# A change to a kernel

A Trainium2 kernel in Tile. Each change is traced through the code before it is run; then its result is given, and at the end why.

## The inputs

From the reference program:

~~~python
D_MODEL = 1024
BATCH = 1
SEQ = 2048
DEPTH = 1
DEC_BATCH = 8
DEC_SEQ = 16
PAST_LEN = 1024
CHUNK = 64
D_MIX = D_MODEL
D_POOL = D_MIX // 4
D_GMLP = (D_MIX - D_POOL) // 2
D_CONV = D_MIX - D_POOL - D_GMLP
POOL_WINDOWS = (2, 4, 8, 16)
N_POOL_GROUPS = len(POOL_WINDOWS)
POOL_GROUP = D_POOL // N_POOL_GROUPS
POOL_CTX = max(POOL_WINDOWS) - 1
GMLP_CHUNK = 128
GMLP_HEADS = 4
GMLP_HEAD_DIM = D_GMLP // GMLP_HEADS
CONV_WIDTH = 31
CONV_CTX = CONV_WIDTH - 1
COL_SIZES = (D_POOL, D_POOL, D_GMLP, D_GMLP, D_GMLP, D_CONV, D_CONV, D_CONV)
D_IN = sum(COL_SIZES)
SPLITS = tuple(int(s) for s in np.cumsum(COL_SIZES)[:-1])
ALPHA = (2 * DEPTH) ** 0.25
BETA = (8 * DEPTH) ** -0.25
LN_EPS = 1e-5
kernel_name = 'hybrid_pool_gmlp_conformer_stream_step'
_first_inputs = setup_inputs
_narrow_inputs = setup_inputs
~~~

The reference program's inputs, by name, type and shape:

~~~text
x_prompt: float32 [1, 2048, 1024]
x_sample: float32 [8, 16, 1024]
state_pool: float32 [1, 8, 15, 256]
state_conv: float32 [1, 8, 30, 384]
w_in: float32 [1, 1024, 2816]
pool_w: float32 [1, 4, 64, 64]
pool_scale: float32 [1, 256]
gmlp_ln_g: float32 [1, 384]
gmlp_ln_b: float32 [1, 384]
gmlp_w: float32 [1, 4, 128, 128]
gmlp_b: float32 [1, 4, 128]
conv_w: float32 [1, 31, 384]
conv_b: float32 [1, 384]
conv_ln_g: float32 [1, 384]
conv_ln_b: float32 [1, 384]
conv_pw_w: float32 [1, 384, 384]
conv_pw_b: float32 [1, 384]
w_out: float32 [1, 1024, 1024]
b_out: float32 [1, 1024]
ln_g: float32 [1, 1024]
ln_b: float32 [1, 1024]
~~~

## The kernel

This version passes the check below.

~~~python
import heapq
from contextlib import ExitStack
import concourse.bass as bass
import concourse.tile as tile
from concourse import mybir
from concourse._compat import with_exitstack
from concourse.masks import make_identity
F32 = mybir.dt.float32
F32R = mybir.dt.float32r
AF = mybir.ActivationFunctionType
ALU = mybir.AluOpType
D = 1024
P = 128
KT = D // P
SEQ = 2048
NB, TS = 8, 16
NTILE = SEQ // P + 1
POOLC, CONVC = 15, 30
TAPS = 31
ALPHA = 2.0 ** 0.25
EPS = 1e-5
COL = {"a": 0, "ga": 256, "u": 512, "v": 896, "gb": 1280, "c1": 1664, "c2": 2048, "gc": 2432}
GROUPS = [
    [("c2", 0), ("c1", 0), ("c2", 1)],
    [("c1", 1), ("c2", 2), ("c1", 2)],
    [("ga", 0), ("a", 0)],
    [("ga", 1), ("a", 1)],
    [("v", 0), ("v", 1), ("v", 2)],
    [("gb", 0), ("gb", 1), ("gb", 2)],
    [("u", 0), ("u", 1), ("u", 2)],
    [("gc", 0), ("gc", 1), ("gc", 2)],
]
BLOCKS = [list(range(0, 6)), list(range(6, 12)), list(range(12, 17))]
TMAX = 768
TAILQ = 9
RING, STAGE = 6, 4
START = 6.0
WARM = 8
STEP = 3.9
CST = {}
_n = 0
for _name, _w in [("cb", 3), ("clg", 3), ("clb", 3), ("pwb", 3), ("psc", 2), ("bs", 4), ("bss", 4),
                  ("invw", 2), ("mask", 2), ("cnt", 32), ("cw", 3 * TAPS)]:
    CST[_name] = (_n, _n + _w)
    _n += _w
NCST = _n
def splits(total):
    tiles = total // P
    n = -(-tiles // 3)
    out, t = [], 0
    for i in range(n):
        w = -(-(tiles - t) // (n - i))
        out.append((t * P, w * P))
        t += w
    return out
@with_exitstack
def encoder_kernel(ctx: ExitStack, tc: tile.TileContext, a):
    nc = tc.nc
    PS = bass.MemoryType.PSUM
    const = ctx.enter_context(tc.tile_pool(name="const", bufs=1))
    core = ctx.enter_context(tc.tile_pool(name="core", bufs=1))
    psm = ctx.enter_context(tc.tile_pool(name="psm", bufs=6, space=PS))
    pst = ctx.enter_context(tc.tile_pool(name="pst", bufs=2, space=PS))
    dram = ctx.enter_context(tc.tile_pool(name="dram", bufs=1, space=bass.MemoryType.DRAM))
    ctx.enter_context(tc.manual_schedule())
    class Clock:
        pe = START
        dve = 0.0
        seq = 0
    events, fill = [], []
    def after(us, fn):
        Clock.seq += 1
        heapq.heappush(events, (Clock.pe + us, Clock.seq, fn))
    def run_fill():
        while fill and Clock.dve < Clock.pe - 0:
            fill.pop(0)[1]()
    def drain(tag=None):
        while fill and (tag is None or any(t == tag for t, _ in fill)):
            fill.pop(0)[1]()
    def poll(us):
        Clock.pe += us
        while events and events[0][0] <= Clock.pe:
            heapq.heappop(events)[2]()
        run_fill()
    def flush():
        while events:
            heapq.heappop(events)[2]()
    class Vector:
        def __getattr__(self, name):
            fn = getattr(nc.vector, name)
            def call(*args, **kw):
                size = kw["in_"] if name.startswith("bn") else kw["out"] if "out" in kw else args[0]
                n = 1
                for d in size.shape[1:]:
                    n *= d
                over = 0.13 if name == "scalar_tensor_tensor" else 0.07
                Clock.dve += over + 1 * n / (1920 if name == "tensor_scalar" else 960)
                return fn(*args, **kw)
            return call
    vec = Vector()
    warm = const.tile([P, 1], F32, name="warm")
    nc.vector.memset(warm, 0.0)
    nc.scalar.activation(out=warm, in_=warm, func=AF.Silu)
    mhalf = const.tile([P, 1], F32, name="mhalf")
    nc.gpsimd.memset(mhalf, -0.5)
    ring = {}
    def split(hi, lo, src, then=None):
        nc.scalar.copy(hi, src)
        def low():
            vec.tensor_tensor(out=lo, in0=src, in1=hi.bitcast(F32), op=ALU.subtract)
            if then is not None:
                then()
        if ring.get("ready"):
            after(1.0, low)
        else:
            low()
    def stage():
        return core.tile([P, TMAX], F32, tag="stage", bufs=STAGE, name="stage")
    class Piece:
        def __init__(self, key, src, cols):
            self.key, self.n, self.cols = key, src.shape[1], cols
            self.st = stage()[:, :self.n * cols].rearrange("p (k c) -> p k c", k=self.n)
            nc.sync.dma_start(out=self.st, in_=src)
        def split(self, then=None):
            hi = core.tile([P, 2, 384], F32R, tag="whi", bufs=RING, name="whi")
            lo = core.tile([P, 2, 384], F32R, tag="wlo", bufs=RING, name="wlo")
            split(hi[:, :self.n, :self.cols], lo[:, :self.n, :self.cols], self.st, then)
            ring.setdefault(self.key, []).append((hi, lo))
    def wslice(key, k, c0, n):
        hi, lo = ring[key][k // 2]
        return hi[:, k % 2, c0:c0 + n], lo[:, k % 2, c0:c0 + n]
    def mm3(outs, kdim=KT, hook=None):
        for k in range(kdim):
            for ps, lhs, rhs in outs:
                lh, ll = lhs(k)
                rh, rl = rhs(k)
                nc.tensor.matmul(ps, lh, rh, start=(k == 0), stop=False)
                nc.tensor.matmul(ps, lh, rl, start=False, stop=False)
                nc.tensor.matmul(ps, ll, rh, start=False, stop=(k == kdim - 1))
            if hook is not None:
                hook(k)
            poll(sum(3 * (o[0].shape[-1] / 2400 + 0.0025) for o in outs))
        Clock.dve = max(Clock.dve, Clock.pe)
    gofs = []
    o = 0
    for g in GROUPS:
        gofs.append(o)
        o += len(g) * P * KT
    def w_in(key, g):
        w = len(GROUPS[g]) * P
        v = a["w_in"][:, gofs[g]:gofs[g] + KT * w].rearrange("p (k c) -> p k c", k=KT)
        return [lambda k0=k0: Piece(key, v[:, k0:k0 + 2, :], w) for k0 in range(0, KT, 2)]
    xhi = [None] * (KT // 2)
    xlo = [None] * (KT // 2)
    class XRow:
        def __init__(self, b, k, mid=None):
            self.k, self.T = k, len(BLOCKS[b]) * P
            t0 = BLOCKS[b][0] * P
            self.st = stage()[:, :self.T]
            src = a["xT"][k * P:(k + 1) * P, t0:t0 + self.T]
            if mid is None:
                nc.sync.dma_start(out=self.st, in_=src)
            else:
                nc.sync.dma_start(out=self.st[:, :384], in_=src[:, :384])
                mid()
                nc.sync.dma_start(out=self.st[:, 384:], in_=src[:, 384:])
        def split(self, then=None, halves=False):
            kp, h = divmod(self.k, 2)
            if h == 0:
                xhi[kp] = core.tile([P, 2, TMAX], F32R, tag=f"xhi{kp}", name=f"xhi{kp}")
                xlo[kp] = core.tile([P, 2, TMAX], F32R, tag=f"xlo{kp}", name=f"xlo{kp}")
            for t in (slice(0, 384), slice(384, self.T)) if halves else (slice(0, self.T),):
                split(xhi[kp][:, h, t], xlo[kp][:, h, t], self.st[:, t], then)
    def xslice(k, t0, n):
        return xhi[k // 2][:, k % 2, t0:t0 + n], xlo[k // 2][:, k % 2, t0:t0 + n]
    wz = const.tile([P, 512], mybir.dt.bfloat16, name="wz")
    nc.gpsimd.memset(wz, 0.0)
    wps = pst.tile([P, 512], F32, tag="tr", name="wps")
    for _ in range(WARM):
        nc.tensor.matmul(wps, wz[:, 0:P], wz, start=True, stop=True)
    wg = w_in((0, 0), 0)
    wv = a["w_in"][:, 0:KT * 384].rearrange("p (k c) -> p k c", k=KT)
    w0 = stage().rearrange("p (k c) -> p k c", k=2)
    whi0 = core.tile([P, 2, 384], F32R, tag="whi", bufs=RING, name="whi")
    wlo0 = core.tile([P, 2, 384], F32R, tag="wlo", bufs=RING, name="wlo")
    ring[0, 0] = [(whi0, wlo0)]
    rows = []
    for k in range(2):
        rows.append(XRow(0, k, lambda k=k: nc.sync.dma_start(out=w0[:, k, :], in_=wv[:, k, :])))
    w1 = wg[1]()
    for k in range(2):
        nc.vector.tensor_copy(whi0[:, k, :], w0[:, k, :])
        nc.vector.tensor_tensor(out=wlo0[:, k, :], in0=w0[:, k, :], in1=whi0[:, k, :].bitcast(F32),
                                op=ALU.subtract)
        rows[k].split(halves=True)
    w1.split()
    for k in range(2, KT, 2):
        rows = [XRow(0, k), XRow(0, k + 1)]
        if k < 6:
            w1 = wg[k // 2 + 1]()
        for r in rows:
            r.split()
        if k < 6:
            w1.split()
    cst = const.tile([P, NCST], F32, name="cst")
    nc.sync.dma_start(out=cst, in_=a["cst"])
    def C(name, j=0, n=1):
        return cst[:, CST[name][0] + j:CST[name][0] + j + n]
    ident = const.tile([P, P], F32, name="ident")
    make_identity(nc, ident)
    cw = const.tile([P, 3 * TAPS], F32, name="cw")
    nc.vector.tensor_scalar_mul(cw, C("cw", 0, 3 * TAPS), 0.5)
    cp = ctx.enter_context(tc.tile_pool(name="convp", bufs=1))
    tmp_cm = tc.tile_pool(name="tmp", bufs=1, reuse_waits="tile")
    tmp = tmp_cm.__enter__()
    vg = tmp.tile([P, 384], F32, name="vg")
    vb = tmp.tile([P, 384], F32, name="vb")
    wst = tmp.tile([P, 4, P], F32, name="wst_c")
    wss = tmp.tile([P, 4, P], F32, name="wss_c")
    pw = tmp.tile([P, 2, P], F32, name="poolw")
    nc.gpsimd.memset(wss, 0.0)
    nc.gpsimd.memset(pw, 0.0)
    def load_v():
        nc.sync.dma_start(out=vg, in_=a["gmlp_ln_g"].partition_broadcast(P))
        nc.sync.dma_start(out=vb, in_=a["gmlp_ln_b"].partition_broadcast(P))
        nc.sync.dma_start(out=wst, in_=a["gw"])
    def load_pool():
        for j in range(2):
            for h in range(2):
                r = slice(h * 64, h * 64 + 64)
                nc.sync.dma_start(out=pw[r, j, r], in_=a["pool_w"][2 * j + h])
    def load_small():
        for i in range(NB):
            r = slice(i * TS, (i + 1) * TS)
            nc.sync.dma_start(out=wss[r, :, r], in_=a["gw"][0:TS, :, 0:TS])
    def keep_lower(w):
        nc.gpsimd.affine_select(out=w, in_=w, compare_op=ALU.is_ge, fill=0.0, base=0,
                                pattern=[[0, 4], [1, P]], channel_multiplier=-1)
    after(12, load_pool)
    after(32, load_v)
    after(45, lambda: keep_lower(wst))
    after(130, load_small)
    after(145, lambda: keep_lower(wss))
    mixd = [dram.tile([P, D], F32, name=f"mix{i}") for i in range(NTILE)]
    halo_a = const.tile([P, 2, POOLC], F32, name="halo_a")
    halo_c = const.tile([P, 3, CONVC], F32, name="halo_c")
    nc.gpsimd.memset(halo_a, 0.0)
    nc.gpsimd.memset(halo_c, 0.0)
    exts = cp.tile([P, 3, NB, CONVC + TS], F32, name="cexts")
    aexts = tmp.tile([P, 2, NB, POOLC + TS], F32, name="aexts")
    def load_states():
        for j in range(3):
            nc.sync.dma_start(out=exts[:, j, :, 0:CONVC], in_=a["state_conv"][j * P:(j + 1) * P])
        for j in range(2):
            nc.sync.dma_start(out=aexts[:, j, :, 0:POOLC], in_=a["state_pool"][j * P:(j + 1) * P])
    def double_states():
        nc.gpsimd.tensor_scalar(exts[:, :, :, 0:CONVC], exts[:, :, :, 0:CONVC], 2.0, 0.0,
                                op0=ALU.mult, op1=ALU.add)
    after(240, load_states)
    after(255, double_states)
    def stats(src, npiece, nm, then):
        st = const.tile([P, npiece, 6], F32, tag=f"st{npiece}", bufs=4, name=nm + "st")
        for i in range(npiece):
            vec.bn_stats(out=st[:, i, :], in_=src(i))
        mv = const.tile([P, 2], F32, tag="mv", bufs=4, name=nm + "mv")
        vec.bn_aggr(out=mv, in_=st.rearrange("p a b -> p (a b)"))
        def rest():
            r = rstd(mv, nm)
            after(1.2, lambda: then(*r))
        after(1.0, rest)
    def rstd(mv, nm):
        rs = const.tile([P, 1], F32, tag="rs", bufs=4, name=nm + "rs")
        nc.gpsimd.tensor_scalar(rs, mv[:, 1:2], 1.0, EPS, op0=ALU.mult, op1=ALU.add)
        nc.gpsimd.tensor_tensor(out=rs, in0=rs, in1=mhalf, op=ALU.pow)
        nm_ = const.tile([P, 1], F32, tag="nm", bufs=4, name=nm + "nm")
        nc.gpsimd.tensor_scalar(nm_, mv[:, 0:1], rs, -1.0, op0=ALU.mult, op1=ALU.mult)
        return rs, nm_
    def normalise(out, src, rs, nm_):
        nc.scalar.activation(out=out, in_=src, func=AF.Identity, scale=rs, bias=nm_)
    pwhi = const.tile([P, 3, 384], F32R, name="pwhi")
    pwlo = const.tile([P, 3, 384], F32R, name="pwlo")
    def load_pw():
        st = [stage()[:, :384] for _ in range(3)]
        for k in range(3):
            nc.sync.dma_start(out=st[k], in_=a["conv_pw_w"][k * P:(k + 1) * P, :])
        for k in range(3):
            split(pwhi[:, k, :], pwlo[:, k, :], st[k])
    conv_state = {}
    def prompt_width(b):
        return min(len(BLOCKS[b]), SEQ // P - BLOCKS[b][0]) * P
    def c_in(b, todo, wkey, hook=None):
        T, Tp = len(BLOCKS[b]) * P, prompt_width(b)
        runs, pss = [], {}
        for what, j, c0 in todo:
            if what == "c2":
                drain(j)
                ext = cp.tile([P, CONVC + TMAX], F32, tag=f"cext{j}", name=f"cext{j}")
                conv_state[(b, "ext", j)] = ext
                nc.gpsimd.tensor_copy(ext[:, 0:CONVC], halo_c[:, j, :])
            for t0, n in splits(T):
                ps = psm.tile([P, 512], F32, tag="mm", name="ps_c")
                pss[(what, j, t0)] = ps
                runs.append((ps[:, :n], lambda k, c0=c0: wslice(wkey, k, c0, P),
                             lambda k, t0=t0, n=n: xslice(k, t0, n)))
        if len(todo) > 1:
            mm3(runs)
        for what, j, c0 in todo:
            ext = conv_state[(b, "ext", j)]
            for t0, n in splits(T):
                if len(todo) == 1:
                    mm3([runs.pop(0)], hook=hook if t0 > 0 else None)
                ps = pss[(what, j, t0)]
                m = max(min(n, Tp - t0), 0)
                pieces = []
                if m > 0:
                    pieces.append((ext[:, CONVC + t0:CONVC + t0 + m], ps[:, :m]))
                if m < n:
                    pieces.append((exts[:, j, :, CONVC:], ps[:, m:n].rearrange("p (b t) -> p b t", b=NB)))
                for e, p in pieces:
                    if what == "c2":
                        nc.scalar.activation(out=e, in_=p, func=AF.Tanh, scale=0.5)
                    else:
                        vec.scalar_tensor_tensor(out=e, in0=e, scalar=1.0, in1=p,
                                                       op0=ALU.add, op1=ALU.mult)
            if what == "c1":
                nc.gpsimd.tensor_copy(halo_c[:, j, :], ext[:, Tp:Tp + CONVC])
                if conv_state.get("held") is None:
                    conv(b, j)
                else:
                    conv_state["held"].append(lambda j=j: conv(b, j))
    def conv(b, j):
        T, Tp = len(BLOCKS[b]) * P, prompt_width(b)
        ext = conv_state[(b, "ext", j)]
        acc = cp.tile([P, TMAX], F32, tag=f"acc{j}", name=f"acc{j}")
        conv_state[(b, "acc", j)] = acc
        parts = [(acc[:, 0:Tp], lambda k: ext[:, k:k + Tp])]
        if T > Tp:
            parts.append((acc[:, Tp:T].rearrange("p (b t) -> p b t", b=NB),
                          lambda k: exts[:, j, :, k:k + TS]))
        def tap(k, out, src):
            w = cw[:, j * TAPS + k:j * TAPS + k + 1]
            if k == 0:
                vec.tensor_scalar(out, src(k), w, C("cb", j), op0=ALU.mult, op1=ALU.add)
            else:
                vec.scalar_tensor_tensor(out=out, in0=src(k), scalar=w, in1=out, op0=ALU.mult, op1=ALU.add)
        for k in range(TAPS):
            for out, src in parts:
                fill.append((j, lambda k=k, out=out, src=src: tap(k, out, src)))
        if T > Tp:
            def states():
                ns = cp.tile([P, 384], F32, tag="s", name="ncs")[:, :(1 + NB) * CONVC]
                ns = ns.rearrange("p (i t) -> p i t", t=CONVC)
                nc.scalar.mul(ns[:, 0, :], ext[:, Tp:Tp + CONVC], 0.5)
                nc.scalar.mul(ns[:, 1:, :], exts[:, j, :, TS:TS + CONVC], 0.5)
                nc.sync.dma_start(out=a["o_conv_p"][j * P:(j + 1) * P], in_=ns[:, 0, :])
                nc.sync.dma_start(out=a["o_conv_s"][j * P:(j + 1) * P], in_=ns[:, 1:, :])
            after(4, states)
    def c_gate(b, todo, wkey, hook=None):
        T = len(BLOCKS[b]) * P
        runs = []
        for j, c0 in todo:
            if j == 0:
                conv_state[(b, "sg")] = cp.tile([P, 3, TMAX], F32, tag="sgc", name="sgc")
            for t0, n in splits(T):
                ps = psm.tile([P, 512], F32, tag="mm", name="ps_gc")
                runs.append((ps[:, :n], lambda k, c0=c0: wslice(wkey, k, c0, P),
                             lambda k, t0=t0, n=n: xslice(k, t0, n)))
        if len(todo) > 1:
            mm3(runs, hook=hook)
        sg = conv_state[(b, "sg")]
        for j, c0 in todo:
            for t0, n in splits(T):
                r = runs.pop(0)
                if len(todo) == 1:
                    mm3([r], hook=hook if t0 > 0 else None)
                nc.scalar.activation(out=sg[:, j, t0:t0 + n], in_=r[0], func=AF.Silu)
    def tail_steps(b):
        st = {}
        def there(t0, i):
            tp = pst.tile([P, 384], F32, tag="tr", name="tp_c")
            for j in range(3):
                nc.tensor.transpose(tp[:, j * P:(j + 1) * P],
                                    conv_state[(b, "acc", j)][:, t0 + i * P:t0 + (i + 1) * P], ident)
            z = cp.tile([P, 384], F32, tag="zc", bufs=6, name="zc")
            after(0.4, lambda: stats(lambda _: tp, 1, "c", lambda rs, nm_: normalise(z, tp, rs, nm_)))
            st["z", t0, i] = z
        def back(t0, n, j):
            tb = pst.tile([P, 384], F32, tag="tr", name="tb_c")
            for i in range(n // P):
                nc.tensor.transpose(tb[:, i * P:(i + 1) * P], st["z", t0, i][:, j * P:(j + 1) * P], ident)
            s = cp.tile([P, 384], F32, tag="s", name="s")
            hi = cp.tile([P, 384], F32R, tag=f"shi{j}", name="shi")
            lo = cp.tile([P, 384], F32R, tag=f"slo{j}", name="slo")
            def gate():
                nc.scalar.activation(out=s[:, :n], in_=tb[:, :n], func=AF.Silu,
                                     scale=C("clg", j), bias=C("clb", j))
                split(hi[:, :n], lo[:, :n], s[:, :n])
            after(0.4, gate)
            st["s", t0, j] = (hi, lo)
        def pointwise(t0, n, j):
            nt = n // P
            if j == 0:
                st["m", t0] = cp.tile([P, 3, 3, P], F32, tag="mixs", bufs=1, name="mixs")
            m = st["m", t0]
            sg = conv_state[(b, "sg")]
            ps = psm.tile([P, 512], F32, tag="mm", name="ps_pw")
            mm3([(ps[:, :n], lambda k: (pwhi[:, k, j * P:(j + 1) * P], pwlo[:, k, j * P:(j + 1) * P]),
                  lambda k: (st["s", t0, k][0][:, :n], st["s", t0, k][1][:, :n]))], 3)
            vec.scalar_tensor_tensor(
                out=m[:, :nt, j, :], scalar=C("pwb", j), op0=ALU.add, op1=ALU.mult,
                in0=ps[:, :n].rearrange("p (i t) -> p i t", t=P),
                in1=sg[:, j, t0:t0 + n].rearrange("p (i t) -> p i t", t=P))
            if j == 2:
                for i in range(nt):
                    after(2, lambda i=i: nc.sync.dma_start(out=mixd[BLOCKS[b][t0 // P + i]][:, 5 * P:8 * P],
                                                           in_=m[:, i].rearrange("p j t -> p (j t)")))
        todo = splits(len(BLOCKS[b]) * P)
        for t0, n in todo:
            for i in range(n // P):
                yield lambda: there(t0, i)
        held, conv_state["held"] = conv_state["held"], None
        for fn in held:
            fn()
        for t0, n in todo:
            yield None
            for j in range(3):
                yield lambda: back(t0, n, j)
            yield None
            for j in range(3):
                yield lambda: pointwise(t0, n, j)
    def spread(steps):
        def go():
            try:
                fn = next(steps)
            except StopIteration:
                return
            if fn is not None:
                fn()
            after(STEP, go)
        go()
    b_state = {}
    def b_v(b, wkey, hook=None):
        tiles = BLOCKS[b]
        zb = tmp.tile([P, TMAX // P, 384], F32, tag="wide", name="zb")
        b_state[b] = zb
        i = 0
        while i < len(tiles):
            run = [q for q in tiles[i:i + 3] if q < NTILE - 1] or [tiles[i]]
            sample = run[0] == NTILE - 1
            vn = tmp.tile([P, 3, 384], F32, tag="vn", bufs=2, name="vn")
            for r, q in enumerate(run):
                ps = psm.tile([P, 512], F32, tag="mm", name="ps_v")
                t0 = (i + r) * P
                mm3([(ps[:, :384], lambda k: xslice(k, t0, P), lambda k: wslice(wkey, k, 0, 384))],
                    hook=hook if i + r == len(tiles) - 1 else None)
                def norm(rs, nm_, o=vn[:, r, :], ps=ps):
                    normalise(o, ps[:, :384], rs, nm_)
                    def gain():
                        nc.gpsimd.tensor_tensor(out=o, in0=o, in1=vg, op=ALU.mult)
                        nc.gpsimd.tensor_tensor(out=o, in0=o, in1=vb, op=ALU.add)
                    after(0.8, gain)
                stats(lambda _: ps[:, :384], 1, "v", norm)
            if sample:
                after(7, lambda vn=vn: nc.sync.dma_start(out=a["o_v"], in_=vn[:, 0, :]))
            def mix(hs, i=i, n=len(run), vn=vn, sample=sample):
                for h in hs:
                    ps = psm.tile([P, 512], F32, tag="mm", name="ps_z")
                    pv = ps[:, :n * 96].rearrange("p (r c) -> p r c", c=96)
                    nc.tensor.matmul(pv, (wss if sample else wst)[:, h, :], vn[:, :n, h * 96:(h + 1) * 96],
                                     start=True, stop=True)
                    nc.scalar.activation(out=zb[:, i:i + n, h * 96:(h + 1) * 96], in_=pv, func=AF.Identity,
                                         bias=C("bss" if sample else "bs", h), scale=1.0)
            after(10, lambda mix=mix: mix((0, 1)))
            after(11.5, lambda mix=mix: mix((2, 3)))
            i += len(run)
    def b_gate(b, wkey, hook=None):
        zb = b_state[b]
        for i in range(len(BLOCKS[b])):
            ps = psm.tile([P, 512], F32, tag="mm", name="ps_gb")
            mm3([(ps[:, :384], lambda k: xslice(k, i * P, P), lambda k: wslice(wkey, k, 0, 384))],
                hook=hook if i == len(BLOCKS[b]) - 1 else None)
            sg = tmp.tile([P, 384], F32, tag="sg", bufs=4, name="sgb")
            nc.scalar.activation(out=sg, in_=ps[:, :384], func=AF.Silu)
            after(11, lambda i=i, sg=sg: nc.gpsimd.tensor_tensor(out=zb[:, i, :], in0=zb[:, i, :], in1=sg,
                                                                op=ALU.mult))
    def b_u(b, wkey, hook=None):
        zb = b_state[b]
        for i, q in enumerate(BLOCKS[b]):
            ps = psm.tile([P, 512], F32, tag="mm", name="ps_u")
            mm3([(ps[:, :384], lambda k: xslice(k, i * P, P), lambda k: wslice(wkey, k, 0, 384))],
                hook=hook if i == len(BLOCKS[b]) - 1 else None)
            def out(ps=ps, i=i, q=q):
                yb = tmp.tile([P, 384], F32, tag="yb", bufs=2, name="yb")
                vec.tensor_tensor(out=yb, in0=ps[:, :384], in1=zb[:, i, :], op=ALU.mult)
                def turn():
                    tp = pst.tile([P, 384], F32, tag="tr", name="tp_b")
                    for j in range(3):
                        nc.tensor.transpose(tp[:, j * P:(j + 1) * P], yb[:, j * P:(j + 1) * P], ident)
                    st = tmp.tile([P, 384], F32, tag="yt", bufs=2, name="yt")
                    after(0.4, lambda: nc.scalar.copy(st, tp))
                    after(2.4, lambda: nc.sync.dma_start(out=mixd[q][:, 2 * P:5 * P], in_=st))
                after(3, turn)
            if i < 3:
                after(4, out)
            else:
                out()
    a_state = {}
    def a_gate(b, j, wkey, c0, hook=None):
        T = len(BLOCKS[b]) * P
        sg = tmp.tile([P, TMAX], F32, tag="sga", bufs=2, name="sga")
        a_state[j] = sg
        for t0, n in splits(T):
            ps = psm.tile([P, 512], F32, tag="mm", name="ps_ga")
            mm3([(ps[:, :n], lambda k: wslice(wkey, k, c0, P), lambda k: xslice(k, t0, n))],
                hook=hook if t0 > 0 else None)
            nc.scalar.activation(out=sg[:, t0:t0 + n], in_=ps[:, :n], func=AF.Silu)
    def a_main(b, j, wkey, c0, hook=None):
        T, Tp = len(BLOCKS[b]) * P, prompt_width(b)
        ext = tmp.tile([P, 1152], F32, tag="vn", bufs=2, name="aext")[:, :POOLC + TMAX]
        nc.gpsimd.tensor_copy(ext[:, 0:POOLC], halo_a[:, j, :])
        for t0, n in splits(T):
            ps = psm.tile([P, 512], F32, tag="mm", name="ps_a")
            mm3([(ps[:, :n], lambda k: wslice(wkey, k, c0, P), lambda k: xslice(k, t0, n))],
                hook=hook if t0 > 0 else None)
            m = max(min(n, Tp - t0), 0)
            if m > 0:
                nc.scalar.copy(ext[:, POOLC + t0:POOLC + t0 + m], ps[:, :m])
            if m < n:
                nc.scalar.copy(aexts[:, j, :, POOLC:], ps[:, m:n].rearrange("p (b t) -> p b t", b=NB))
        nc.gpsimd.tensor_copy(halo_a[:, j, :], ext[:, Tp:Tp + POOLC])
        d = tmp.tile([P, 1152], F32, tag="vn", bufs=2, name="dpool")
        def windows(x, s1, s2, out, L, first):
            cur, w, bufs_ = x, 1, [s1, s2]
            for step in range(1 if j == 0 else 3):
                lo = 2 * w - 1
                dst = bufs_[step % 2]
                vec.tensor_tensor(out=dst(lo, L), in0=cur(lo, L), in1=cur(lo - w, L - w), op=ALU.add)
                cur, w = dst, 2 * w
            dst = s2 if cur is s1 else s1
            vec.scalar_tensor_tensor(out=dst(POOLC, L), in0=cur(POOLC - w, L - w), scalar=C("mask", j),
                                           in1=cur(POOLC, L), op0=ALU.mult, op1=ALU.add)
            if first:
                vec.tensor_tensor(out=dst(POOLC, POOLC + 16), in0=dst(POOLC, POOLC + 16),
                                        in1=C("cnt", 16 * j, 16), op=ALU.mult)
            vec.scalar_tensor_tensor(out=out, in0=dst(POOLC, L), scalar=C("invw", j), in1=x(POOLC, L),
                                           op0=ALU.mult, op1=ALU.subtract)
        wide = tmp.tile([P, TMAX // P, 384], F32, tag="wide", name="s12").rearrange("p a b -> p (a b)")
        s1, s2 = wide[:, 0:POOLC + TMAX], wide[:, POOLC + TMAX:2 * (POOLC + TMAX)]
        windows(lambda p, q: ext[:, p:q], lambda p, q: s1[:, p:q], lambda p, q: s2[:, p:q],
                d[:, 0:Tp], POOLC + Tp, b == 0)
        if T > Tp:
            r1 = tmp.tile([P, NB, POOLC + TS], F32, tag="r1", name="r1")
            r2 = tmp.tile([P, NB, POOLC + TS], F32, tag="r2", name="r2")
            windows(lambda p, q: aexts[:, j, :, p:q], lambda p, q: r1[:, :, p:q], lambda p, q: r2[:, :, p:q],
                    d[:, Tp:T].rearrange("p (b t) -> p b t", b=NB), POOLC + TS, False)
            def states():
                nc.sync.dma_start(out=a["o_pool_p"][j * P:(j + 1) * P], in_=ext[:, Tp:Tp + POOLC])
                nc.sync.dma_start(out=a["o_pool_s"][j * P:(j + 1) * P], in_=aexts[:, j, :, TS:TS + POOLC])
            after(4, states)
        sg = a_state[j]
        def mix(t0, n):
            ps = psm.tile([P, 512], F32, tag="mm", name="ps_pool")
            nc.tensor.matmul(ps[:, :n], pw[:, j, :], d[:, t0:t0 + n], start=True, stop=True)
            st = tmp.tile([P, 384], F32, tag="ya", bufs=2, name="ya")
            vec.scalar_tensor_tensor(out=st[:, :n], in0=ps[:, :n], scalar=C("psc", j),
                                           in1=sg[:, t0:t0 + n], op0=ALU.mult, op1=ALU.mult)
            for i in range(n // P):
                after(2, lambda i=i: nc.sync.dma_start(out=mixd[BLOCKS[b][t0 // P + i]][:, j * P:(j + 1) * P],
                                                       in_=st[:, i * P:(i + 1) * P]))
        for i, (t0, n) in enumerate(splits(T)):
            after(9 + 2 * i, lambda t0=t0, n=n: mix(t0, n))
    class Loader:
        def __init__(self, jobs):
            self.jobs, self.out, self.used = list(jobs), [], 0
            self.start()
        def start(self):
            while self.jobs and self.used + self.jobs[0][1] <= STAGE:
                fn, w = self.jobs.pop(0)
                self.used += w
                self.out.append((fn(), w))
        def next(self, n=1):
            for _ in range(n):
                if self.out:
                    job, w = self.out.pop(0)
                    job.split(lambda w=w: self.free(w))
        def free(self, w):
            self.used -= w
            self.start()
        def hook(self, plan):
            return lambda k: self.next(plan.get(k, 0))
    LASTB, LASTG = len(BLOCKS) - 1, len(GROUPS) - 1
    def group_work(b, g, hook):
        key, group = (b, g), GROUPS[g]
        what = group[0][0]
        if what in ("v", "gb", "u"):
            {"v": b_v, "gb": b_gate, "u": b_u}[what](b, key, hook)
        elif what in ("c1", "c2"):
            todo = [(w, j, c * P) for c, (w, j) in enumerate(group)]
            if g == 0:
                c_in(b, todo[:2], key)
                todo = todo[2:]
            for i, t in enumerate(todo):
                c_in(b, [t], key, hook if i == len(todo) - 1 else None)
        elif g == LASTG:
            c_gate(b, [(0, 0)], key)
            c_gate(b, [(1, P), (2, 2 * P)], key, hook)
        else:
            for c, (what, j) in enumerate(group):
                {"ga": a_gate, "a": a_main}[what](b, j, key, c * P, hook if c == len(group) - 1 else None)
    ring["ready"] = True
    after(60, load_pw)
    for b in range(len(BLOCKS)):
        if b > 0:
            drain()
            conv_state["held"] = []
            spread(tail_steps(b - 1))
        for g in range(LASTG):
            loads = Loader([(fn, 1) for fn in w_in((b, g + 1), g + 1)])
            after(6, loads.next)
            after(9, loads.next)
            group_work(b, g, loads.hook({1: 1, 3: 1}))
        if b < LASTB:
            W = [(fn, 1) for fn in w_in((b + 1, 0), 0)]
            X = [(lambda k=k: XRow(b + 1, k), 1) for k in range(KT)]
            loads = Loader(W[:2] + X[:1] + W[2:3] + X[1:3] + W[3:] + X[3:])
            group_work(b, LASTG, loads.hook({1: 1, 2: 1, 3: 2, 4: 2, 5: 2, 6: 2, 7: 1}))
            loads.next(2)
            X = None
    flush()
    tmp_cm.__exit__(None, None, None)
    op = ctx.enter_context(tc.tile_pool(name="outp", bufs=1, reuse_waits="tile"))
    ahead = {}
    class Mixed:
        def __init__(self, q):
            self.q = q
            self.st = [(c0, n, stage()[:, :n]) for c0, n in ((0, TMAX), (TMAX, D - TMAX))]
            for c0, n, st in self.st:
                nc.sync.dma_start(out=st, in_=mixd[q][:, c0:c0 + n])
        def split(self, then=None):
            mhi = op.tile([P, KT, P], F32R, tag="mhi", bufs=3, name="mhi")
            mlo = op.tile([P, KT, P], F32R, tag="mlo", bufs=3, name="mlo")
            for c0, n, st in self.st:
                split(mhi.rearrange("p k t -> p (k t)")[:, c0:c0 + n],
                      mlo.rearrange("p k t -> p (k t)")[:, c0:c0 + n], st, then if c0 > 0 else None)
            ahead[self.q] = (mhi, mlo)
    wv = a["w_out"].rearrange("(k p) c -> p k c", p=P)
    wo = []
    class WRow:
        def __init__(self, k):
            self.k, self.st = k, stage()
            nc.sync.dma_start(out=self.st, in_=wv[:, k, 0:TMAX])
        def split(self, then=None):
            kp, h = divmod(self.k, 2)
            if h == 0:
                wo.append((core.tile([P, 2, TMAX], F32R, tag=f"xhi{kp}", name=f"wohi{kp}"),
                           core.tile([P, 2, TMAX], F32R, tag=f"xlo{kp}", name=f"wolo{kp}")))
            split(wo[kp][0][:, h, :], wo[kp][1][:, h, :], self.st, then)
    jobs = [(lambda q=q: Mixed(q), 2) for q in range(3)]
    for kp in range(KT // 2):
        jobs += [(lambda k=k: WRow(k), 1) for k in (2 * kp, 2 * kp + 1)]
        jobs.append((lambda kp=kp: Piece("wo", wv[:, 2 * kp:2 * kp + 2, TMAX:D], D - TMAX), 1))
    loads = Loader(jobs)
    group_work(LASTB, LASTG, loads.hook({1: 2, 2: 1, 3: 2, 4: 1, 5: 2, 6: 1}))
    while loads.out:
        loads.next()
        flush()
    bc = {}
    for nm in ("b_out", "ln_g", "ln_b"):
        bc[nm] = op.tile([P, D], F32, name=nm)
        nc.sync.dma_start(out=bc[nm], in_=a[nm].partition_broadcast(P))
    nc.gpsimd.tensor_scalar(bc["b_out"], bc["b_out"], 1.0 / ALPHA, 0.0, op0=ALU.mult, op1=ALU.add)
    def wout(k, c0, n):
        if c0 >= TMAX:
            return wslice("wo", k, c0 - TMAX, n)
        hi, lo = wo[k // 2]
        return hi[:, k % 2, c0:c0 + n], lo[:, k % 2, c0:c0 + n]
    NS = ((0, 384), (384, 384), (768, 256))
    resid = {}
    last = const.tile([P, KT, 6], F32, name="last")
    def load_resid(q):
        xr = op.tile([P, D], F32, tag="xr", bufs=4, name="xr")
        nc.sync.dma_start(out=xr, in_=a["x_prompt"][q * P:(q + 1) * P, :] if q < NTILE - 1 else a["x_sample"])
        resid[q] = xr
    def add_bias(q):
        nc.gpsimd.tensor_tensor(out=resid[q], in0=resid[q], in1=bc["b_out"], op=ALU.add)
    def out_runs(q):
        mhi, mlo = ahead.pop(q)
        runs = []
        for c0, n in NS:
            ps = psm.tile([P, 512], F32, tag="mm", name="ps_o")
            runs.append((ps[:, :n], lambda k: (mhi[:, k, :], mlo[:, k, :]), lambda k, c0=c0, n=n: wout(k, c0, n)))
        return runs
    def out_finish(q, runs, together):
        y = resid[q]
        for (c0, n), r in zip(NS, runs):
            if not together:
                mm3([r])
            vec.scalar_tensor_tensor(out=y[:, c0:c0 + n], in0=y[:, c0:c0 + n], scalar=ALPHA,
                                     in1=r[0], op0=ALU.mult, op1=ALU.add)
            if q == NTILE - 1:
                for i in range(c0 // P, (c0 + n) // P):
                    vec.bn_stats(out=last[:, i, :], in_=y[:, i * P:(i + 1) * P])
        dst = a["o_y"][q * P:(q + 1) * P, :] if q < NTILE - 1 else a["o_ys"]
        if q < NTILE - 1:
            def norm(rs, nm_):
                normalise(y, y, rs, nm_)
                after(1.2, gain)
            def gain():
                vec.tensor_tensor(out=y, in0=y, in1=bc["ln_g"], op=ALU.mult)
                vec.tensor_tensor(out=y, in0=y, in1=bc["ln_b"], op=ALU.add)
                after(2.5, lambda: nc.sync.dma_start(out=dst, in_=y))
            after(0.2, lambda: stats(lambda i: y[:, i * 512:(i + 1) * 512], 2, "o", norm))
        else:
            mv = const.tile([P, 2], F32, name="lmv")
            vec.bn_aggr(out=mv, in_=last.rearrange("p a b -> p (a b)"))
            rs, nm_ = rstd(mv, "l")
            c2 = slice(896, D)
            normalise(y[:, c2], y[:, c2], rs, nm_)
            nc.gpsimd.tensor_tensor(out=y[:, c2], in0=y[:, c2], in1=bc["ln_g"][:, c2], op=ALU.mult)
            nc.gpsimd.tensor_tensor(out=y[:, c2], in0=y[:, c2], in1=bc["ln_b"][:, c2], op=ALU.add)
            halves = (slice(0, 448), slice(448, 896))
            for c in halves:
                vec.scalar_tensor_tensor(out=y[:, c], in0=y[:, c], scalar=mv[:, 0:1], in1=bc["ln_g"][:, c],
                                         op0=ALU.subtract, op1=ALU.mult)
            for c in halves:
                vec.scalar_tensor_tensor(out=y[:, c], in0=y[:, c], scalar=rs, in1=bc["ln_b"][:, c],
                                         op0=ALU.mult, op1=ALU.add)
                nc.sync.dma_start(out=dst[:, c], in_=y[:, c])
            nc.sync.dma_start(out=dst[:, c2], in_=y[:, c2])
    for q in range(4):
        load_resid(q)
    for q in range(3):
        add_bias(q)
    both = [out_runs(q) for q in range(2)]
    mm3([r for t in both for r in t])
    for q in range(2):
        out_finish(q, both[q], True)
    tail = tail_steps(LASTB)
    nxt = Mixed(3)
    for q in range(2, NTILE):
        if tail is not None and (not fill or q == TAILQ):
            drain()
            conv_state["held"] = []
            after(2.5, lambda tail=tail: spread(tail))
            tail = None
        if q + 1 < NTILE:
            after(3, nxt.split)
            nxt = Mixed(q + 2) if q + 2 < NTILE else None
            after(3, lambda q=q: add_bias(q + 1))
        if 4 <= q + 2 < NTILE:
            after(9.5 if q == 2 else 1, lambda q=q: load_resid(q + 2))
        out_finish(q, out_runs(q), False)
    flush()
_OUTS = {
    "o_y": (SEQ, D), "o_ys": (P, D), "o_pool_p": (256, POOLC), "o_conv_p": (384, CONVC),
    "o_pool_s": (256, NB, POOLC), "o_conv_s": (384, NB, CONVC), "o_v": (P, 384),
}
def kernel(**inputs):
    import numpy as np
    import concourse.bacc as bacc
    from concourse.bass_utils import run_bass_kernel_spmd
    x = {k: np.asarray(v) for k, v in inputs.items()}
    f32 = np.float32
    xs = x["x_sample"].reshape(P, D)
    win = x["w_in"][0]
    parts = []
    for g in GROUPS:
        cols = np.concatenate([win[:, COL[n] + j * P:COL[n] + (j + 1) * P] for n, j in g], axis=1)
        parts.append(cols.reshape(KT, P, -1).transpose(1, 0, 2).reshape(P, -1))
    cst = np.zeros((P, NCST), f32)
    def put(name, arr):
        cst[:, CST[name][0]:CST[name][1]] = arr
    for name, key, n in (("cb", "conv_b", 3), ("clg", "conv_ln_g", 3), ("clb", "conv_ln_b", 3),
                         ("pwb", "conv_pw_b", 3), ("psc", "pool_scale", 2)):
        put(name, x[key][0].reshape(n, P).T)
    put("bs", x["gmlp_b"][0].T)
    put("bss", np.concatenate([x["gmlp_b"][0][:, :TS].T] * NB, axis=0))
    put("cw", x["conv_w"][0].T.reshape(3, P, TAPS).transpose(1, 0, 2).reshape(P, 3 * TAPS))
    win_of = [[2, 4], [8, 16]]
    for j in range(2):
        for h in range(2):
            r, w = slice(64 * h, 64 * h + 64), win_of[j][h]
            cst[r, CST["invw"][0] + j] = 1.0 / w
            cst[r, CST["mask"][0] + j] = float(h)
            for t in range(16):
                cst[r, CST["cnt"][0] + 16 * j + t] = w / min(w, t + 1)
    arrays = {
        "xT": np.concatenate([x["x_prompt"][0].T, xs.T], axis=1),
        "x_prompt": x["x_prompt"][0], "x_sample": xs,
        "w_in": np.concatenate(parts, axis=1), "w_out": x["w_out"][0],
        "cst": cst, "gw": x["gmlp_w"][0].transpose(2, 0, 1), "pool_w": x["pool_w"][0],
        "conv_pw_w": x["conv_pw_w"][0],
        "state_pool": x["state_pool"][0].transpose(2, 0, 1),
        "state_conv": x["state_conv"][0].transpose(2, 0, 1),
        "gmlp_ln_g": x["gmlp_ln_g"][0], "gmlp_ln_b": x["gmlp_ln_b"][0],
        "b_out": x["b_out"][0], "ln_g": x["ln_g"][0], "ln_b": x["ln_b"][0],
    }
    arrays = {f"in_{k}": np.ascontiguousarray(v) for k, v in arrays.items()}
    nc = bacc.Bacc("TRN2", target_bir_lowering=False, num_devices=1, dynamic_dma_scratch_size=1024)
    aps = {}
    for k, v in arrays.items():
        aps[k[3:]] = nc.dram_tensor(k, v.shape, mybir.dt.from_np(v.dtype), kind="ExternalInput").ap()
    for k, s in _OUTS.items():
        aps[k] = nc.dram_tensor(k, s, F32, kind="ExternalOutput").ap()
    with tile.TileContext(nc) as tc:
        encoder_kernel(tc, aps)
    got = run_bass_kernel_spmd(nc, [arrays], core_ids=[0]).results[0]
    return (
        got["o_y"].reshape(1, SEQ, D),
        got["o_ys"].reshape(NB, TS, D),
        np.ascontiguousarray(got["o_pool_p"].T).reshape(1, 1, POOLC, 256),
        np.ascontiguousarray(got["o_conv_p"].T).reshape(1, 1, CONVC, 384),
        np.ascontiguousarray(got["o_pool_s"].transpose(1, 2, 0))[None],
        np.ascontiguousarray(got["o_conv_s"].transpose(1, 2, 0))[None],
        got["o_v"].reshape(1, NB, TS, 384),
    )
~~~

## The check

Each version is built for the chip and then run in the instruction-level simulator with its race detector on. The run must end, and the outputs must be finite and agree with the reference within bounds. A version can fail by a data race, a semaphore race, a deadlock, NaN or inf, wrong values, a read of memory that it has not written, or a refusal by the build. The simulator fills memory that was never written with NaN and refuses most reads of bytes that still belong to an earlier tile. Tile gives a tile its slot at its first write; tiles of one tag take their slots in the order in which the code first writes them, while other ready work may be reordered; a deadlock over slots is found when the kernel is built.

## Change 1, to the kernel above

~~~diff
--- before.py
+++ after.py
@@ -72,7 +72,7 @@
         Clock.seq += 1
         heapq.heappush(events, (Clock.pe + us, Clock.seq, fn))
     def run_fill():
-        while fill and Clock.dve < Clock.pe - 0:
+        while fill and Clock.dve < Clock.pe - 1:
             fill.pop(0)[1]()
     def drain(tag=None):
         while fill and (tag is None or any(t == tag for t, _ in fill)):
~~~

### Trace

1. The diff has one hunk. In `run_fill` the bound goes from `Clock.pe - 0` to `Clock.pe - 1`. It alters when entries of `fill` (the `tap` closures of `conv`) are issued. They read `cext{j}`, `exts`, `cw`, `cst` and `acc{j}` and write `acc{j}`. It also moves `Clock.dve`. No shape, tag, bank or operand changes.

2. Does the event order move? `after` keys on `Clock.pe + us`. `Clock.pe` changes only in `poll`, by an amount taken from matmul widths: 3·(384/2400+0.0025) = 0.4875 per k for one 384-wide run. `Clock.dve` is read only in `run_fill` and in `Clock.dve = max(Clock.dve, Clock.pe)`. `tap` calls no `after`, so `Clock.seq` is untouched. Events fire in the same order in blocks 0 to 2; only taps slide later.

3. One run by hand. After `mm3`, dve ≥ pe; take them equal at 0. A 768-wide tap costs 0.13+0.8 = 0.93.
Old: taps issue at pe 0.49, 0.98, 1.95, 2.93, so 4 taps (dve 3.72), and a fifth at 3.9.
New: the bound first turns positive at pe 1.46. Taps issue at 1.46, 1.95, 2.93 and 3.9 (2.79 < 2.9), so 4 taps with dve 3.72, then raised to 3.9.
In the old case dve 4.65 carries over into the next run. So on average a run issues somewhat fewer taps and more are left for the drains.

4. Are leftover taps issued before `acc` is read? For b = 1, 2, `drain()` precedes `spread(tail_steps(b - 1))`, so all 93 taps of block b-1 are issued before the first `there` transposes `acc`. For the last block, `drain()` precedes `after(2.5, lambda tail=tail: spread(tail))`. Both drains are unconditional on the clock.

5. Is `cext{j}` reallocated while taps still wait to read the old tile? `drain(j)` stands before `ext = cp.tile(... tag=f"cext{j}")`, and it pops until no entry with tag j remains. New `acc{j}` tiles come from `conv(b, j)`, which is held in `conv_state["held"]` until the last `there` has been issued. The first tap, which is the first write, therefore follows every read of the earlier `acc{j}` in program order. A later tap keeps that order.

6. `exts` in block 2: the taps read `exts[:, j, :, k:k + TS]`. The writers are `load_states` (240), `double_states` (255) and `c_in`, all fixed on `Clock.pe`. Delaying the readers cannot put them ahead of a writer. Nothing rewrites `exts` afterwards, and `cp` stays open after `tmp` closes.

7. The remaining coupling is `if tail is not None and (not fill or q == TAILQ)`. Does the starting q move, and is it bounded? Block 2 has T = 640 and Tp = 512, so each tap is two parts costing 0.663+0.263 = 0.93. That gives 93·0.93 ≈ 86 µs. Block 2 groups g2 to g7 give about 16 column tiles × 6.5 ≈ 105 µs of PE clock, shared with splits, windows and stats. So `fill` may empty near the start of the output loop, and the change can push the start later. `q == TAILQ` caps it at 9.

8. Worst case, a start at q = 9: is `mixd[12..16][:, 5P:8P]` written before `Mixed` reads it? One q costs 8·3·(1024/2400+3·0.0025) = 10.42 µs. `splits(640)` gives (0,384) and (384,256).
`Mixed(12)` is built at q = 10 and `Mixed(q + 2)` reads `mixd` at construction, 10.42 µs after the start of q = 9.
The tail steps begin: 5 `there`, None, 3 `back`, None, 3 `pointwise`. The third `pointwise` is step 12, at 2.5+12·3.9 ≈ 49 µs, plus 2 for the DMA.
A start at q = 9 would read unwritten DRAM.

9. The safe bound follows. During the tail, `pointwise` adds about 1 to 1.5 µs each to `Clock.pe`, and polls add slack per step.
Tiles 12 to 14 are written about 53 to 57 µs after the start, and tile 12 is read at the top of q = 10. This needs a start at q ≤ 4 (62 µs plus the `pointwise` time); q = 5 gives about 52+3 µs and is marginal.
Tiles 15 and 16 come at step 20, about 85 to 90 µs, and are read at q = 13 and q = 14. A start at q = 4 gives 94 µs, which is enough.
So `TAILQ = 9` does not protect the read; the moment `fill` empties does.

10. When does `fill` empty? In block 2, `held` is released after 6 `there` steps (about 25 µs), so taps run from g1 on.
PE clock from g1 to the loop is about 19×6.5 + 21 (the first two output tiles) ≈ 145 µs.
Other VectorE work: weight splits 7×4×0.85 = 24, tail of block 1 about 9, windows 12, stats and gates 12, `w_out` and `Mixed` splits 14. That totals about 71.
Adding 86 gives 157, plus losses at each `max` reset. So about 12 to 25 µs remain at q = 2.
Each q spends about 5.5 µs on other VectorE work, leaving about 5 µs for taps. The old start therefore falls near q = 4 to 6, at the edge of step 9.

11. What the change costs: whenever dve lags at the end of an `mm3`, the reset discards the gap. The old code ends runs with dve ≥ pe. The new code ends them in [pe-1, pe-0.07] unless other work fills the gap, losing up to about 0.5 µs per run. About 35 to 45 runs lose 10 to 20 µs, which is two to four more q.

12. Weighing. Steps 2 to 6 close. The tail start moves from at most q = 5 to about 6 to 9. `Mixed(12)` then issues `nc.sync.dma_start(out=st, in_=mixd[q][:, c0:c0 + n])` before `pointwise` stores columns 640:1024. The estimate is coarse, and an old start at q = 2 would leave room. The forecast is a read of unwritten `mixd` bytes, surfacing as NaN if DRAM reads are not refused.

Verdict before the run: it reads memory that it has not written, or goes out of bounds (chance of passing: 35 in 100).

### Result

The version produced NaN or inf.

~~~text
NonfiniteError: mix12_194 has 16384 nan elements, 16.666666666666664%
~~~

## Trying a fix

Step 12, resting on steps 8 and 9, found it: in mix12_194, 16384 elements are 128 columns of 128 partitions, 16.67% of the 768-wide load, hence columns 640 to 767. Postponed taps delay the tail; the repair must cap its start at q = 4.

~~~diff
--- before.py
+++ after.py
@@ -33,5 +33,5 @@
 BLOCKS = [list(range(0, 6)), list(range(6, 12)), list(range(12, 17))]
 TMAX = 768
-TAILQ = 9
+TAILQ = 4
 RING, STAGE = 6, 4
 START = 6.0
~~~

Counting only output-loop time, tile 12 is stored by about 58 µs after the start and read at 62.5; tiles 15 and 16 are stored by about 93 at worst, and tile 15 is read at 93.8. The early drain issues all taps before any transpose of acc and needs no new slots. The tight margin for tile 15, where each step can overshoot by one poll, is the main risk. Chance of passing: 90 in 100.

The patched version passed the check.

The run shows that `TAILQ = 4` gets every store of `mixd` issued before its load; it does not show at which q the tail starts. The cause's "must cap its start at q = 4" is too narrow: a lower cap serves too. The patch cures the fault and keeps `Clock.pe - 1`, but gives up spreading taps left at q = 4. `Mixed(q + 2)` still relies on the clock. The patched version was not run on a chip.

## Why change 1 failed

Dependencies follow the order in which the code issues accesses, so a load issued before its store gets no wait for it; the code and the message bear this out. In the passing kernel only the timing of `fill` protected these lines: it emptied early enough, and nothing tied `Mixed` to the stores. On a chip (not run) the same order would feed stale DRAM into rows of `o_y`.

The trace in hindsight. Steps 8 and 9 decided it, and the result settles step 12's doubt about how the read surfaces.
Step 9, "about 53 to 57 µs": the least is 49.3+4.4+2 = 55.7; "52+3" is 52.1+4.4; "about 85 to 90 µs" for tiles 15 and 16 is at least 80.5+4.4+2.9+2 = 89.8.
Step 10, "7×4×0.85 = 24": from g1 on, 8×0.60+16×0.87 = 18.7; "about 5.5 µs" per q is 6.2; "≈ 145 µs" omits six `pointwise` runs, 8.8 µs; "windows 12" is 7.4.
Steps 10 to 12 estimated the starting q. Step 11's "up to about 0.5 µs per run" is too small: its own interval, from pe-1, allows 1 µs. In block 2 no tap costs more than 0.663, so a run that taps alone fill ends at least 0.34 µs behind. The failing run shows only that the start moved too late; the patched version agrees with step 9's bound of q ≤ 4 without showing that q = 5 would fail.

To carry over. When a change to a host-side pacing clock moves the point at which deferred work is issued, find every condition that tests that queue (`not fill`) and check that each store it triggers is still issued before the fixed-position load of the same bytes.
